# A change to a kernel

A Trainium2 kernel in Tile for eight cores. Each change is traced through the code before it is run; then its result is given, and at the end why.

## The inputs

From the reference program:

~~~python
D_MODEL = 2048
BATCH = 1
SEQ = 256
DEPTH = 1
GLA_HEADS = 4
GLA_KEY_DIM = D_MODEL // 2
GLA_VALUE_DIM = D_MODEL
GLA_HEAD_K = GLA_KEY_DIM // GLA_HEADS
GLA_HEAD_V = GLA_VALUE_DIM // GLA_HEADS
GK_RANK = 16
GATE_LOGIT_NORMALIZER = 16.0
CHUNK = 64
CONV_WIDTH = D_MODEL
CONV_K = 3
FFN_HIDDEN = ((8 * D_MODEL + 3 * 256 - 1) // (3 * 256)) * 256
EPS = 1e-6
IN_SPLITS = [
    GLA_KEY_DIM,
    GLA_KEY_DIM,
    GLA_VALUE_DIM,
    GLA_VALUE_DIM,
    GK_RANK,
    CONV_WIDTH,
    CONV_WIDTH,
    CONV_WIDTH,
    D_MODEL,
    D_MODEL,
]
IN_COLS = int(sum(IN_SPLITS))
SPLIT_IDX = [int(i) for i in np.cumsum(IN_SPLITS)[:-1]]
kernel_name = "hybrid_gla_shortconv_gated_merge"
_drawn_inputs = setup_float32
def setup_float32(seed: int = 0) -> dict:
    key = jax.random.key(0)
    ks = jax.random.split(key, 12)
    f32 = jnp.float32
    nrm = lambda k, shape, scale: jax.random.normal(k, shape, f32) * scale
    return {
        "x": nrm(ks[0], (BATCH, SEQ, D_MODEL), 1.0),
        "mix_norm_w": 1.0 + nrm(ks[1], (DEPTH, D_MODEL), 0.02),
        "w_in": nrm(ks[2], (DEPTH, D_MODEL, IN_COLS), D_MODEL ** -0.5),
        "w_gk_up": nrm(ks[3], (DEPTH, GK_RANK, GLA_KEY_DIM), GK_RANK ** -0.5),
        "b_gk_up": nrm(ks[4], (DEPTH, GLA_KEY_DIM), 0.1),
        "gla_norm_w": 1.0 + nrm(ks[5], (DEPTH, GLA_HEAD_V), 0.02),
        "conv_w": nrm(ks[6], (DEPTH, CONV_K, CONV_WIDTH), CONV_K ** -0.5),
        "w_out": nrm(ks[7], (DEPTH, D_MODEL, D_MODEL), D_MODEL ** -0.5),
        "ffn_norm_w": 1.0 + nrm(ks[8], (DEPTH, D_MODEL), 0.02),
        "w_gate_up": nrm(ks[9], (DEPTH, D_MODEL, 2 * FFN_HIDDEN), D_MODEL ** -0.5),
        "w_down": nrm(ks[10], (DEPTH, FFN_HIDDEN, D_MODEL), FFN_HIDDEN ** -0.5),
        "final_norm_w": 1.0 + nrm(ks[11], (D_MODEL,), 0.02),
    }
def setup_float32(seed=0):
    import zlib
    import numpy as np
    out = dict(_drawn_inputs(seed))
    spreads = {}
    factors = {'b_gk_up': 4.433, 'gla_norm_w': 8.0, 'ffn_norm_w': 4.424, 'final_norm_w': 2.909}
    for name, (base, spread) in spreads.items():
        noise = np.random.default_rng([zlib.crc32(name.encode()), seed]).standard_normal(out[name].shape)
        drawn = base * np.exp(spread * noise) if base else spread * noise
        out[name] = __import__('jax').numpy.asarray(drawn.astype(out[name].dtype))
    for name, factor in factors.items():
        out[name] = (out[name] * factor).astype(out[name].dtype)
    return out
def setup_inputs():
    return {k: jnp.asarray(v).astype(jnp.bfloat16) for k, v in setup_float32(0).items()}
~~~

## The kernel

This version passes the check below.

~~~python
import numpy as np
import concourse.bass as bass
from concourse import mybir
from concourse.libnrt import PhysicalAddress, get_dma_mask_from_physical, logical_to_physical_core_id
from concourse.masks import make_identity
BF = mybir.dt.bfloat16
F32 = mybir.dt.float32
AF = mybir.ActivationFunctionType
ALU = mybir.AluOpType
ET = mybir.EngineType
EPS = 1e-6
ALL8 = ("core_a", "core_b", "hbm")
def input_shard_spec():
    return {
        "b_gk_up": (None, ("core_a", "core_b")),
        "w_gk_up": (None, None, ("core_a", "core_b")),
        "conv_w": (None, None, ALL8),
        "ffn_norm_w": (None, ALL8),
        "gla_norm_w": (None, "hbm"),
        "final_norm_w": (ALL8,),
        "w_out": (None, None, ALL8),
        "w_down": (None, None, ALL8),
    }
def kernel(tc, ins, outs):
    nc = tc.nc
    out = outs[0]
    x, w_in, w_gu = ins["x"], ins["w_in"], ins["w_gate_up"]
    RG = [list(range(8))]
    mm, act, dve, pool_e, sp = nc.tensor.matmul, nc.scalar.activation, nc.vector, nc.gpsimd, nc.sync
    SYNC = mybir.DependencyInfo(mybir.DependencyClass.Sync, mybir.DependencyReason.DATA)
    sb_cm = tc.sbuf_pool(name="sb", bufs=1)
    ps_cm = tc.psum_pool(name="ps", bufs=1)
    with sb_cm as sb, ps_cm as ps:
        def T(shape, dt, name, tag=None):
            return sb.tile(shape, dt, name=name, tag=tag or name)
        def acc(shape, dt=F32, name="acc"):
            return ps.tile(shape, dt, name=name, tag="acc", bufs=5)
        def sm(shape, dt=F32, name="sm"):
            return ps.tile(shape, dt, name=name, tag="sm", bufs=3)
        scr = T([128, 2, 256], BF, "scr")
        gkr = T([128, 256], BF, "gkr")
        ssr = T([128, 256], BF, "ssr")
        mr0 = T([128, 8, 2, 128], BF, "mr0")
        mr1 = [T([128, 8, 128], BF, f"mr1{b}") for b in range(2)]
        hr = T([128, 2, 2, 8, 128], BF, "hr")
        hsr = T([128, 256], BF, "hsr")
        ar = [T([128, 8, 256], BF, f"ar{c}") for c in range(6)]
        FW = (256, 192, 64)
        fr0 = T([128, 8, 136], F32, "fr0")
        fr1 = T([128, 8, 144], F32, "fr1")
        c1, c2 = 8 + FW[1] // 2, 8 + 128
        fr = [fr0[:, :, 0:129], fr1[:, :, 7:c1], fr1[:, :, c1:c2 + 1]]
        shared = [scr, gkr, ssr, mr0, *mr1, hr, hsr, *ar, fr0, fr1]
        NS = 14
        with tc.collective(replica_groups=RG, shared_outs=[s[0:64] if s is ar[5] else s[:] for s in shared], sems=NS) as cc, \
                tc.manual_schedule(engines={ET.PE, ET.Activation, ET.DVE, ET.SP, ET.Pool}):
            sems = list(cc.sems)
            def bcast(dst, src, pat):
                s = sems.pop(0)
                inc = cc.remote_dma_broadcast_einops(dst, src, remote_sem=s, repeat=pat)
                cc.wait_inc(s, inc, acquire=[dst])
            class Several:
                def __init__(self):
                    self.s, self.inc, self.dsts = sems.pop(0), 0, []
                def send(self, dst, src, pat):
                    self.inc += cc.remote_dma_broadcast_einops(dst, src, remote_sem=self.s, repeat=pat)
                    self.dsts.append(dst)
                def wait(self):
                    cc.wait_inc(self.s, self.inc, acquire=self.dsts)
            def sibling(dst, src):
                s = sems.pop(0)
                for arm in tc.SwitchCoreId([ET.Pool], n=256):
                    r = arm.logical % 8
                    to = logical_to_physical_core_id(arm.logical - r + (r ^ 1))
                    pa = PhysicalAddress.from_phys(to)
                    mask = get_dma_mask_from_physical(arm.pa.phys, to)
                    cc.remote_dma_fused([bass.RemoteDMATransfer(
                        dma_engine_mask=mask, srcs=[src], dsts=[bass.Dst(dst, rid=pa.rid, pnc=pa.pnc, write_sem=s.sem)])])
                cc.wait_inc(s, 16, acquire=[dst])
            warm = T([128, 256], BF, "warm")
            dve.memset(warm[:], 0.0)
            wps = acc([128, 256], F32, "wps")
            for i in range(12):
                mm(wps[:], lhsT=warm[:, 0:128], rhs=warm[:], start=True, stop=True)
            X = [T([128, 2048], BF, f"x{t}") for t in range(2)]
            xs = [[X[t][:, h * 1024:(h + 1) * 1024] for h in range(2)] for t in range(2)]
            crow = T([16, 128], BF, "crow")
            nc.scalar.dma_start(out=crow[:], in_=ins["mix_norm_w"][0, :].rearrange("(k p) -> k p", p=128))
            for h in range(2):
                for t in range(2):
                    (sp if h == 0 else nc.scalar).dma_start(out=xs[t][h], in_=x[0, t * 128:(t + 1) * 128, h * 1024:(h + 1) * 1024])
            nc.scalar.preload_act_table_set("natural_log_exp_and_others")
            pid = sp.partition_id()
            vpid = dve.partition_id()
            par = dve.snap(vpid % 2)
            opp = dve.snap(1 - vpid % 2)
            mycol = dve.snap(vpid * 256)
            mykk = dve.snap(vpid * 2)
            qkcol = sp.snap((pid % 2) * 1024 + (pid // 2) * 256)
            chain = []
            def wload(dst, src, depth=3, paced=True):
                d = sp.dma_start(out=dst, in_=src)
                if paced:
                    if len(chain) >= depth:
                        tc.add_manual_dep(d.ins, chain[-depth], SYNC, reason="pace")
                    chain.append(d.ins.name)
                return d.ins
            held = {}
            def hold(key, ins_):
                held.setdefault(key, []).append(ins_)
            def release(key, after):
                for i_ in held.pop(key, []):
                    tc.add_manual_dep(i_, after.ins.name, SYNC, reason="hold")
            def kview(w, k0, k1, col):
                return w[0, k0 * 128:k1 * 128, col].rearrange("(k p) n -> p k n", p=128)
            def group(name, col0, n):
                tiles = []
                for i in range(2):
                    tl = T([128, 8, n], BF, f"{name}{i}")
                    d = wload(tl[:], kview(w_in, i * 8, (i + 1) * 8, bass.ds(pid * n + col0, n)))
                    if (name, i) == ("wxc", 0):
                        hold("gk", d)
                    tiles.append(tl)
                return lambda k, a=0, b=n: tiles[k // 8][:, k % 8, a:b]
            def group1(name, col0, n):
                tl = T([128, 16, n], BF, name)
                for i in range(2):
                    wload(tl[:, i * 8:i * 8 + 8, :], kview(w_in, i * 8, (i + 1) * 8, bass.ds(pid * n + col0, n)))
                return lambda k, a=0, b=n: tl[:, k, a:b]
            wgk = T([128, 256], BF, "wgk")
            wqk = [T([128, 8, 256], BF, f"wqk{i}") for i in range(2)]
            for i in range(4):
                wload(wqk[i // 2][:, (i % 2) * 4:(i % 2) * 4 + 4, :], kview(w_in, i * 4, i * 4 + 4, bass.ds(qkcol, 256)), depth=6)
                wload(wgk[i * 16:i * 16 + 16, :], ins["w_gk_up"][0, :, :], paced=False)
            def Wqk(k, a, b):
                return wqk[k // 8][:, k % 8, a:b]
            gwo = T([128, 2, 128], BF, "gwo")
            dve.memset(gwo[:], 0.0)
            wload(gwo[:, :, 0:16], w_in[0, bass.ds(pid * 256, 256), 6144:6160].rearrange("(k p) n -> p k n", p=128), paced=False)
            wv = [T([128, 8, 256], BF, f"wv{i}") for i in range(2)]
            for i in range(4):
                wload(wv[i // 2][:, (i % 2) * 4:(i % 2) * 4 + 4, :],
                      kview(w_in, i * 4, i * 4 + 4, bass.ds(pid * 256 + 2048, 256)), depth=6)
                wload(wgk[64 + i * 16:80 + i * 16, :], ins["w_gk_up"][0, :, :], paced=False)
            pmf = T([128, 2], F32, "pmf")
            pm_np = np.zeros((8, 128, 2), np.float32)
            for r in range(8):
                for s in range(128):
                    if s % 16 < 2:
                        pm_np[r, s, 0] = float(r // 2 == s // 32)
                        pm_np[r, s, 1] = 1.0
            pm_d = nc.inline_tensor(pm_np)
            wload(pmf[:], pm_d[bass.ds(pid, 1), :, :].rearrange("a s n -> (a s) n"), paced=False)
            Wxc = group("wxc", 10256, 256)
            Wgc = group("wgc", 8208, 256)
            Wmb = group("wmb", 14352, 256)
            Wgb = group("wgb", 6160, 256)
            Wma = group1("wma", 12304, 256)
            Wg = group1("wg", 4096, 256)
            wo = [T([128, 8, 256], BF, f"wo{i}", tag=f"wv{i}") for i in range(2)]
            for k0, k1 in ((0, 4), (4, 8), (8, 16)):
                d = wload(wo[k0 // 8][:, k0 % 8:k0 % 8 + k1 - k0, :], kview(ins["w_out"], k0, k1, slice(0, 256)), depth=4)
                if k0 == 4:
                    hold("sss", d)
            gp0 = [T([128, 8, 384], BF, f"gp0{i}", tag=f"wxc{i}") for i in range(2)]
            up0 = [T([128, 8, 384], BF, f"up0{i}", tag=f"wgc{i}") for i in range(2)]
            for i in range(4):
                wload(gp0[i // 2][:, (i % 2) * 4:(i % 2) * 4 + 4, :],
                          kview(w_gu, i * 4, i * 4 + 4, bass.ds(pid * 704, 384)))
            for k0, k1, key in ((0, 2, None), (2, 4, "mg0"), (4, 8, "mg10"), (8, 10, "mg11"), (10, 12, "hr0"), (12, 16, "hr1")):
                d = wload(up0[k0 // 8][:, k0 % 8:k0 % 8 + k1 - k0, :],
                          kview(w_gu, k0, k1, bass.ds(pid * 704 + 5632, 384)), depth=4)
                if key:
                    hold(key, d)
            gu1 = [T([128, 8, 704], BF, f"gu1{i}", tag=["wma", "wg"][i]) for i in range(2)]
            for s_ in range(2):
                for i in range(2):
                    d = wload(gu1[i][:, :, s_ * 384:s_ * 384 + 320], kview(w_gu, i * 8, i * 8 + 8, bass.ds(pid * 704 + s_ * 5632 + 384, 320)))
                    if s_ == 0:
                        hold(["hr1", "hss"][i], d)
            wd = [T([128, 8 if c < 5 else 4, 256], BF, f"wd{c}", tag=["wqk0", "wqk1", "wmb0", "wmb1", "wgb0", "wgb1"][c]) for c in range(6)]
            wdv = ins["w_down"][0, :, :].rearrange("(r f) n -> f r n", r=8)
            for c in (0, 1, 5, 2, 3, 4):
                if c < 5:
                    wload(wd[c][:], wdv[c * 128:c * 128 + 128, :, :])
                else:
                    for b in range(2):
                        wload(wd[5][b * 64:b * 64 + 64, :, :], wdv[640:704, :, :].rearrange("f (a b) n -> b f a n", b=2)[b])
            fnw = ins["final_norm_w"]
            wfb = T([128, 256], BF, "wfb")
            wload(wfb[:], fnw[None, :].broadcast(0, 128) if hasattr(fnw[None, :], "broadcast") else fnw[None, :].to_broadcast([128, 256]))
            ident = T([128, 128], BF, "ident")
            make_identity(nc, ident[:])
            m01 = T([16, 1], F32, "m01")
            dve.tensor_scalar(m01[:], ident[0:16, 0:1], -1.0, None, op0=ALU.add)
            epsb = T([128, 1], F32, "epsb")
            pool_e.memset(epsb[:], EPS)
            crow2 = T([128, 128], BF, "crow2")
            dve.memset(crow2[:], 0.0)
            ones = T([128, 128], BF, "ones")
            pool_e.memset(ones[:], 1.0)
            pool_e.dma_start(out=crow2[0:2, :], in_=ins["b_gk_up"][0, :].rearrange("(k p) -> k p", p=128))
            pool_e.dma_start(out=crow2[2:4, :], in_=ins["gla_norm_w"][0, :].rearrange("(k p) -> k p", p=128))
            pool_e.dma_start(out=crow2[4:10, :], in_=ins["conv_w"][0, :, :].rearrange("j (k p) -> (j k) p", p=128))
            pool_e.dma_start(out=crow2[10:12, :], in_=ins["ffn_norm_w"][0, :].rearrange("(k p) -> k p", p=128))
            zeros = T([128, 256], F32, "zeros")
            pool_e.memset(zeros[:], 0.0)
            cps = sm([128, 16], BF, "cps")
            nc.tensor.transpose(cps[:], crow[:, :], ident[0:16, 0:16])
            cw = T([128, 16], F32, "cw")
            dve.tensor_copy(cw[:], cps[:])
            pm = [T([128, 128], BF, f"pm{i}") for i in range(2)]
            xTa = T([128, 16, 256], BF, "xT")
            xT = [xTa[:, h * 8:h * 8 + 8, :] for h in range(2)]
            xTn = [T([128, 8, 256], BF, f"xTn{h}") for h in range(2)]
            ss = [[T([128, 1], F32, f"ss{t}{h}") for h in range(2)] for t in range(2)]
            junk = T([128, 1024], BF, "junk")
            junk2 = T([128, 1024], BF, "junk2")
            rs = [T([128, 1], F32, f"rs{t}") for t in range(2)]
            def rstd_of(dst, tmp, a, n):
                act(tmp, a, AF.Ln, scale=1.0 / n, bias=epsb[:])
                act(dst, tmp, AF.Exp, scale=-0.5)
            XE0 = ((0, 0, 4, False), (1, 0, 4, False), (0, 4, 4, False), (1, 4, 2, True), (1, 6, 2, False))
            XE1 = ((0, 0, 8, True), (1, 0, 4, False), (1, 4, 4, False))
            for h in range(2):
                tps = []
                for t in range(2):
                    tp = acc([128, 8, 128], BF, "tpx")
                    for k in range(8):
                        nc.tensor.transpose(tp[:, k, :], X[t][:, h * 1024 + k * 128:h * 1024 + (k + 1) * 128], ident[:])
                    tps.append(tp)
                for t, k, n, on_act in (XE0, XE1)[h]:
                    if on_act:
                        for j in range(k, k + n):
                            act(xT[h][:, j, t * 128:(t + 1) * 128], tps[t][:, j, :], AF.Copy, scale=cw[:, h * 8 + j:h * 8 + j + 1])
                    else:
                        dve.tensor_tensor(xT[h][:, k:k + n, t * 128:(t + 1) * 128], tps[t][:, k:k + n, :],
                                          cw[:, h * 8 + k:h * 8 + k + n, None].to_broadcast([128, n, 128]), op=ALU.mult)
            xown = T([128, 2, 256], BF, "xown")
            dve.tensor_copy(xown[:], xTa[:, bass.ds(mykk, 2), :])
            def squares(h):
                act(junk[:], xs[0][h], AF.Square, accum_out=ss[0][h][:])
                dve.scalar_tensor_tensor(junk2[:], xs[1][h], 1.0, xs[1][h], op0=ALU.mult, op1=ALU.mult,
                                         accum_out=ss[1][h][:])
            squares(0)
            dgh = [T([128, 128], BF, f"dgh{t}") for t in range(2)]
            dgl = [T([128, 128], BF, f"dgl{t}") for t in range(2)]
            def xk(k, a=0, b=256):
                return xTn[k // 8][:, k % 8, a:b]
            def xr(k, a=0, b=256):
                return xT[k // 8][:, k % 8, a:b]
            def colmm(W, a, n=128, t0=0, t1=256, name="pc", xf=None, mid=None):
                p = acc([128, t1 - t0], F32, name)
                for k in range(16):
                    mm(p[:n, :], lhsT=W(k, a, a + n), rhs=(xf or xk)(k, t0, t1), start=(k == 0), stop=(k == 15))
                    if mid and k == 7:
                        mid()
                return p
            def halves(W, name, xf, mid={}):
                p = [acc([128, 256], F32, f"{name}{b}") for b in range(2)]
                n = 0
                for h, b in ((0, 0), (0, 1), (1, 0), (1, 1)):
                    for k in range(h * 8, h * 8 + 8):
                        mm(p[b][:], lhsT=W(k, b * 128, b * 128 + 128), rhs=xf(k), start=(k == 0), stop=(k == 15))
                        n += 1
                        if n in mid:
                            mid[n]()
                return p
            pqk = [acc([128, 256], F32, f"pqk{b}") for b in range(2)]
            for i in range(4):
                for b in range(2):
                    for k in range(i * 4, i * 4 + 4):
                        mm(pqk[b][:], lhsT=Wqk(k, b * 128, b * 128 + 128), rhs=xr(k), start=(k == 0), stop=(k == 15))
                    if (i, b) == (3, 0):
                        pgk = sm([128, 256], F32, "pgk")
                        for k in range(2):
                            mm(pgk[:], lhsT=gwo[:, k, :], rhs=xown[:, k, :], start=(k == 0), stop=(k == 1))
                        gkp = T([16, 256], BF, "gkp")
                        release("gk", act(gkp[:], pgk[0:16, :], AF.Copy))
                        bcast(gkr[:], gkp[:], "R p f -> S (R p) f")
                        squares(1)
            rtmp = [T([128, 1], F32, f"rtmp{t}") for t in range(2)]
            for t in range(2):
                dve.tensor_tensor(rtmp[t][:], ss[t][0][:], ss[t][1][:], op=ALU.add)
            for t in range(2):
                act(rtmp[t][:], rtmp[t][:], AF.Ln, scale=1.0 / 2048, bias=epsb[:])
            for t in range(2):
                act(rs[t][:], rtmp[t][:], AF.Exp, scale=-0.5)
            for t in range(2):
                dve.tensor_scalar(dgh[t][:], ident[:], rs[t][:], None, op0=ALU.mult)
            for t in range(2):
                dve.scalar_tensor_tensor(dgl[t][:], ident[:], rs[t][:], dgh[t][:], op0=ALU.mult, op1=ALU.subtract)
            gkn = T([128, 256], BF, "gkn")
            def rms_rows():
                rbp = sm([128, 256], F32, "rbp")
                for t in range(2):
                    mm(rbp[:, t * 128:(t + 1) * 128], lhsT=ones[:], rhs=dgh[t][:], start=True, stop=False)
                    mm(rbp[:, t * 128:(t + 1) * 128], lhsT=ones[:], rhs=dgl[t][:], start=False, stop=True)
                rb = T([128, 256], F32, "rb")
                act(rb[:], rbp[:], AF.Copy)
                dve.tensor_tensor(gkn[:], gkr[:], rb[:], op=ALU.mult)
                qk = T([128, 2, 256], BF, "qk")
                for b in range(2):
                    dve.tensor_tensor(qk[:, b, :], pqk[b][:], rb[:], op=ALU.mult)
                sibling(scr[:], qk[:])
                return rb, qk
            psv = [acc([128, 256], F32, f"psv{t}") for t in range(2)]
            for q_ in range(4):
                if q_ == 3:
                    rb, qk = rms_rows()
                for t in range(2):
                    for k in range(q_ * 4, q_ * 4 + 4):
                        mm(psv[t][:], lhsT=xr(k, t * 128, t * 128 + 128), rhs=wv[k // 8][:, k % 8, :], start=(k == 0), stop=(k == 15))
            pool_e.tensor_tensor(xTn[1][:], xT[1], rb[:, None, :].to_broadcast([128, 8, 256]), op=ALU.mult)
            vt = []
            for t in range(2):
                v = T([128, 256], BF, f"v{t}")
                act(v[:], psv[t][:], AF.Copy, scale=rs[t][:])
                vt.append(v)
            dve.tensor_tensor(xTn[0][:], xT[0], rb[:, None, :].to_broadcast([128, 8, 256]), op=ALU.mult)
            xo = T([128, 2, 256], BF, "xo")
            for t in range(2):
                dve.tensor_copy(xo[:, t, :], X[t][:, bass.ds(mycol, 256)])
            cps2 = sm([128, 128], BF, "cps2")
            cw2 = T([128, 12], F32, "cw2")
            psgk = sm([128, 2, 256], F32, "psgk")
            def gk_t():
                nc.tensor.transpose(cps2[:], crow2[:, :], ident[:])
                act(cw2[:], cps2[:, 0:12], AF.Copy)
            def gk_mm():
                for d in range(2):
                    mm(psgk[:, d, :], lhsT=wgk[:, d * 128:(d + 1) * 128], rhs=gkn[:], start=True, stop=True)
            pxc = halves(Wxc, "pxc", xr, {4: gk_t, 8: gk_mm})
            xc = []
            za = [T([128, 256], F32, f"za{d}") for d in range(2)]
            zm = [T([128, 256], F32, f"zm{d}") for d in range(2)]
            B = [T([128, 256], F32, f"B{d}") for d in range(2)]
            E = T([128, 2, 2, 256], F32, "E")
            pM = T([128, 2], F32, "pM")
            gM = T([128, 2], F32, "gM")
            nb = T([128, 2, 2, 2], F32, "nb")
            for d in range(2):
                act(za[d][:], psgk[:, d, :], AF.Abs, bias=cw2[:, d:d + 1])
            for d in range(2):
                dve.tensor_scalar(zm[d][:], psgk[:, d, :], cw2[:, d:d + 1], 0.0, op0=ALU.add, op1=ALU.min)
            for d in range(2):
                act(za[d][:], za[d][:], AF.Exp, scale=-1.0)
                act(za[d][:], za[d][:], AF.Ln, bias=1.0)
            def mids(d):
                Bm = B[d][:].rearrange("p (c f) -> p c f", c=2)[:, :, 63]
                dve.tensor_scalar(nb[:, 0, d, :], Bm, -1.0 / 16, float(np.log(1.0 / 16)), op0=ALU.mult, op1=ALU.add)
                dve.tensor_scalar(nb[:, 1, d, :], Bm, 1.0 / 16, None, op0=ALU.mult)
                dve.tensor_tensor(pM[:, d:d + 1], B[d][:, 191:192], B[d][:, 63:64], op=ALU.subtract)
            for d in range(2):
                dve.tensor_tensor(zm[d][:], zm[d][:], za[d][:], op=ALU.subtract)
                if d == 1:
                    mids(0)
                dve.tensor_tensor_scan(B[d][:], zm[d][:], zeros[:], 0.0, op0=ALU.add, op1=ALU.add)
            mids(1)
            for d in range(2):
                for s_, sg_ in ((0, 1.0), (1, -1.0)):
                    for c in range(2):
                        act(E[:, s_, d, c * 128:c * 128 + 128], B[d][:, c * 128:c * 128 + 128], AF.Exp, scale=sg_ / 16,
                            bias=nb[:, s_, d, c:c + 1])
                act(gM[:, d:d + 1], pM[:, d:d + 1], AF.Exp, scale=1.0 / 16)
            for b in range(2):
                tt = T([128, 256], F32, f"xc{b}")
                dve.tensor_tensor(tt[:], pxc[b][:], rb[:], op=ALU.mult)
                xc.append(tt)
            u = []
            cv = []
            pgc = halves(Wgc, "pgc", xk)
            def conv(b):
                c1 = T([128, 256], F32, f"cv{b}")
                w0, w1, w2 = (cw2[:, 4 + 2 * j + b:5 + 2 * j + b] for j in range(3))
                dve.tensor_scalar(c1[:], u[b][:], w2, None, op0=ALU.mult)
                dve.scalar_tensor_tensor(c1[:, 1:], u[b][:, :255], w1, c1[:, 1:], op0=ALU.mult, op1=ALU.add)
                dve.scalar_tensor_tensor(c1[:, 2:], u[b][:, :254], w0, c1[:, 2:], op0=ALU.mult, op1=ALU.add)
                cv.append(c1)
            def u_mult():
                for b in range(2):
                    uu = T([128, 256], F32, f"u{b}")
                    dve.tensor_tensor(uu[:], pgc[b][:], xc[b][:], op=ALU.mult)
                    u.append(uu)
            qkd = T([128, 2, 2, 256], BF, "qkd")
            ke = T([128, 2, 128], BF, "ke")
            for i in range(2):
                pool_e.tensor_scalar(pm[i][:], ones[:], pmf[:, i:i + 1], None, op0=ALU.mult)
            for src, slot in ((qk, par), (scr, opp)):
                dve.tensor_tensor(qkd[:, bass.ds(slot, 1), :, :].rearrange("p a d f -> p (a d f)"),
                                  src[:].rearrange("p d f -> p (d f)"),
                                  E[:, bass.ds(slot, 1), :, :].rearrange("p a d f -> p (a d f)"), op=ALU.mult)
            qd, kd = qkd[:, 0], qkd[:, 1]
            for d in range(2):
                dve.tensor_scalar(ke[:, d, :], kd[:, d, 0:128], gM[:, d:d + 1], None, op0=ALU.mult)
            u_mult()
            tmb = []
            psc = sm([128, 384], F32, "psc")
            S = T([128, 384], BF, "S")
            S2 = T([128, 2, 128], BF, "S2")
            def scores():
                for j, (kt, ks, qs) in enumerate(((kd, 0, 0), (kd, 128, 128), (ke, 0, 128))):
                    for d in range(2):
                        mm(psc[:, j * 128:(j + 1) * 128], lhsT=kt[:, d, ks:ks + 128], rhs=qd[:, d, qs:qs + 128],
                           start=(d == 0), stop=(d == 1))
                dve.tensor_copy(S[:], psc[:])
                pool_e.affine_select(S2[:], S[:, 0:256].rearrange("p (a f) -> p a f", a=2), pattern=[[0, 2], [1, 128]],
                                     compare_op=ALU.is_ge, fill=0.0, base=0, channel_multiplier=-1)
                conv(0)
                conv(1)
            pmb = halves(Wmb, "pmb", xk, {16: scores})
            for b in range(2):
                tt = T([128, 256], F32, f"tmb{b}", tag=f"zm{b}")
                act(tt[:], pmb[b][:], AF.Copy)
                tmb.append(tt)
            pso = sm([128, 2, 256], F32, "pso")
            sqo = T([128, 2, 256], BF, "sqo", tag="qk")
            osb = T([128, 2, 256], F32, "osb", tag="junk")
            pss = sm([128, 256], F32, "pss")
            sss = T([16, 256], BF, "sss")
            def hi_lo(dst, p):
                hi = T([16, 256], BF, "hi")
                act(hi[:], p[0:16, :], AF.Copy)
                return dve.scalar_tensor_tensor(dst[:], hi[:], m01[:], p[0:16, :], op0=ALU.mult, op1=ALU.add)
            sqs = T([128, 256], BF, "sqs")
            def out_mm():
                for b in range(2):
                    bs = slice(b * 128, b * 128 + 128)
                    mm(pso[:, b, 0:128], lhsT=vt[0][:, bs], rhs=S2[:, 0, :], start=True, stop=True)
                    mm(pso[:, b, 128:256], lhsT=vt[0][:, bs], rhs=S[:, 256:384], start=True, stop=False)
                    mm(pso[:, b, 128:256], lhsT=vt[1][:, bs], rhs=S2[:, 1, :], start=False, stop=True)
                act(sqo[:], pso[:], AF.Square)
                act(osb[:], pso[:], AF.Copy)
                dve.tensor_tensor(sqs[:], sqo[:, 0, :], sqo[:, 1, :], op=ALU.add)
            def sum_mm():
                mm(pss[:], lhsT=ones[:], rhs=sqs[:], start=True, stop=True)
                release("sss", hi_lo(sss, pss))
                bcast(ssr[:], sss[:], "R p f -> S (R p) f")
            out_mm()
            pgb = halves(Wgb, "pgb", xk, {10: sum_mm})
            yb = []
            for b in range(2):
                y = T([128, 256], F32, f"yb{b}", tag=f"B{b}")
                dve.tensor_tensor(y[:], pgb[b][:], cv[b][:], op=ALU.mult)
                yb.append(y)
            ya = []
            def gla_norm():
                prs = sm([128, 256], F32, "prs")
                mm(prs[:], lhsT=pm[0][:], rhs=ssr[:], start=True, stop=True)
                ro = T([128, 256], F32, "ro", tag="rb")
                rstd_of(ro[:], ro[:], prs[:], 512)
                nc.scalar.preload_act_table_set("silu_and_others")
                for b in range(2):
                    y = T([128, 256], F32, f"ya{b}", tag=f"xc{b}")
                    dve.scalar_tensor_tensor(y[:], osb[:, b, :], cw2[:, 2 + b:3 + b], ro[:], op0=ALU.mult, op1=ALU.mult)
                    ya.append(y)
            pxo = sm([128, 2, 256], BF, "pxo")
            for t in range(2):
                for b in range(2):
                    nc.tensor.transpose(pxo[:, b, t * 128:(t + 1) * 128], xo[:, t, b * 128:(b + 1) * 128], ident[:])
            xoT = T([128, 2, 256], F32, "xoT", tag="junk2")
            dve.tensor_copy(xoT[:], pxo[:])
            xwT = [T([128, 256], F32, f"xwT{b}", tag=f"za{b}") for b in range(2)]
            wf5 = T([128, 2], F32, "wf5")
            dve.tensor_scalar(wf5[:], cw2[:, 10:12], 0.5, None, op0=ALU.mult)
            for b in range(2):
                dve.tensor_scalar(xwT[b][:], xoT[:, b, :], cw2[:, 10 + b:11 + b], None, op0=ALU.mult)
            mg0 = T([128, 2, 128], BF, "mg0")
            mg1 = [T([128, 128], BF, f"mg1{b}") for b in range(2)]
            def ma_act(b, t, p):
                ta = T([128, 128], F32, f"ta{b}{t}", tag=f"ta{b}")
                act(ta[:], p[:], AF.Tanh, scale=0.5)
                return ta
            def ma_ya(b, t, ta):
                dve.scalar_tensor_tensor(ta[:], ta[:], 1.0, ya[b][:, t * 128:t * 128 + 128], op0=ALU.add, op1=ALU.mult)
            def g_mm(b, t):
                p = colmm(Wg, b * 128, t0=t * 128, t1=t * 128 + 128, name="pg")
                sg = T([128, 128], F32, f"sg{b}{t}", tag=f"sg{b}")
                act(sg[:], p[:], AF.Silu)
                return sg
            def merge(b, t, ta, sg, dst):
                dve.tensor_tensor(ta[:], ta[:], sg[:], op=ALU.mult)
                return dve.tensor_tensor(dst, ta[:], yb[b][:, t * 128:t * 128 + 128], op=ALU.add)
            pma = [colmm(Wma, 0, t0=0, t1=128, name="pma", mid=gla_norm)]
            pma.append(colmm(Wma, 128, t0=0, t1=128, name="pma"))
            tas = [ma_act(b, 0, pma[b]) for b in range(2)]
            for b in range(2):
                act(tmb[b][:], tmb[b][:], AF.Tanh, scale=0.5)
            for b in range(2):
                ma_ya(b, 0, tas[b])
            for b in range(2):
                dve.scalar_tensor_tensor(yb[b][:], tmb[b][:], 1.0, yb[b][:], op0=ALU.add, op1=ALU.mult)
            for b in range(2):
                sg = g_mm(b, 0)
                last = merge(b, 0, tas[b], sg, mg0[:, b, :])
            release("mg0", last)
            bcast(mr0[:], mg0[:], "R p b f -> S p R b f")
            for b in range(2):
                ta = ma_act(b, 1, colmm(Wma, b * 128, t0=128, t1=256, name="pma"))
                ma_ya(b, 1, ta)
                sg = g_mm(b, 1)
                release(f"mg1{b}", merge(b, 1, ta, sg, mg1[b][:]))
                bcast(mr1[b][:], mg1[b][:], "R p f -> S p R f")
            nc.scalar.preload_act_table_set("natural_log_exp_and_others")
            hs = [T([128, 2, 128], BF, f"hs{t}") for t in range(2)]
            h1a = T([128, 2, 2, 128], F32, "h1", tag="xT")
            h1 = [h1a[:, t] for t in range(2)]
            ab = [T([128, 2, 128], BF, f"ab{t}") for t in range(2)]
            hsq = T([128, 2, 256], BF, "hsq")
            def wout_mm(p, t, db, bs, first, last):
                n = 0
                for b in bs:
                    for r in range(8):
                        rhs = mr0[:, r, b, :] if t == 0 else mr1[b][:, r, :]
                        mm(p[:], lhsT=wo[r // 4][:, (r * 2 + b) % 8, db * 128:db * 128 + 128], rhs=rhs,
                           start=(first and n == 0), stop=(last and n == 8 * len(bs) - 1))
                        n += 1
            hr1s = None
            def wout_evac(t, db, p):
                tsl = slice(t * 128, t * 128 + 128)
                d = dve.scalar_tensor_tensor(hs[t][:, db, :], p[:], wf5[:, db:db + 1], xwT[db][:, tsl], op0=ALU.mult, op1=ALU.add)
                a = act(ab[t][:, db, :], p[:], AF.Copy, scale=0.5)
                dve.scalar_tensor_tensor(h1[t][:, db, :], p[:], 0.5, xoT[:, db, tsl], op0=ALU.mult, op1=ALU.add)
                if t == 0:
                    bcast(hr[:, 0, db], hs[0][:, db, :], "R p f -> S p R f")
                else:
                    hr1s.send(hr[:, 1, db], hs[1][:, db, :], "R p f -> S p R f")
                if db == 1:
                    release(f"hr{t}", a if t == 0 else d)
            def wout_post(t):
                act(hsq[:, :, t * 128:t * 128 + 128], h1[t], AF.Square)
            ph = [acc([128, 128], F32, f"ph{b}") for b in range(2)]
            for db in range(2):
                wout_mm(ph[db], 0, db, (0, 1), True, True)
                wout_evac(0, db, ph[db])
            wout_post(0)
            hr1s = Several()
            ph1 = [acc([128, 128], F32, f"ph{b}") for b in range(2)]
            for db in range(2):
                wout_mm(ph1[db], 1, db, (0,), True, False)
            for db in range(2):
                wout_mm(ph1[db], 1, db, (1,), False, True)
                wout_evac(1, db, ph1[db])
            hr1s.wait()
            wout_post(1)
            hqs = T([128, 256], BF, "hqs")
            dve.tensor_tensor(hqs[:], hsq[:, 0, :], hsq[:, 1, :], op=ALU.add)
            hss = T([16, 256], BF, "hss")
            def hsum():
                p = sm([128, 256], F32, "phs")
                mm(p[:], lhsT=ones[:], rhs=hqs[:], start=True, stop=True)
                hi_lo(hss, p)
                bcast(hsr[:], hss[:], "R p f -> S (R p) f")
            h1n = [T([128, 256], F32, f"h1n{t}", tag=f"u{t}") for t in range(2)]
            rhx = T([128, 258], F32, "rhx")
            rt = [rhx[:, 256 + t:257 + t] for t in range(2)]
            def hnat(t):
                p = sm([128, 256], BF, "phn")
                for db in range(2):
                    nc.tensor.transpose(p[:, db * 128:(db + 1) * 128], ab[t][:, db, :], ident[:])
                return dve.tensor_tensor(h1n[t][:], p[:], xo[:, t, :], op=ALU.add)
            def hrstd():
                p = sm([128, 260], F32, "prh")
                mm(p[:, 0:256], lhsT=pm[1][:], rhs=hsr[:], start=True, stop=True)
                for t in range(2):
                    mm(p[:, 256 + t:257 + t], lhsT=hsr[:, t * 128:t * 128 + 128], rhs=pm[1][:, 0:1], start=True, stop=True)
                rstd_of(rhx[:], rhx[:], p[:, 0:258], 2048)
                nc.scalar.preload_act_table_set("silu_and_others")
            def gw(c, k):
                return gp0[k // 8][:, k % 8, c * 128:c * 128 + 128] if c < 3 else gu1[k // 8][:, k % 8, (c - 3) * 128:(c - 2) * 128]
            def uw(c, k):
                return up0[k // 8][:, k % 8, c * 128:c * 128 + 128] if c < 3 else gu1[k // 8][:, k % 8, 384 + (c - 3) * 128:384 + (c - 2) * 128]
            BK = [2 * r + b for b in range(2) for r in range(8)]
            def gu_mm(p, wf, sl, lo=0, hi=16, mid=None):
                for j in range(lo, hi):
                    k = BK[j]
                    if sl is None:
                        mm(p[:], lhsT=wf(k), rhs=hr[:, :, k % 2, k // 2, :], start=(j == 0), stop=(j == 15))
                    else:
                        mm(p[:, sl * 128:(sl + 1) * 128], lhsT=wf(k), rhs=hr[:, sl, k % 2, k // 2, :],
                           start=(j == 0), stop=(j == 15))
                    if mid and j == 7:
                        mid()
            aT = [T([128 if c < 5 else 64, 256], BF, f"aT{c}", tag=f"aT{c % 3}") for c in range(6)]
            ars = []
            def glu(c, pg, pu):
                n = 128 if c < 5 else 64
                gt = T([128, 256], F32, f"gt{c}", tag=["B0", "B1"][c % 2])
                dve.tensor_tensor(gt[:n, :], pg, rhx[:n, 0:256], op=ALU.mult)
                act(gt[:n, :], gt[:n, :], AF.Silu)
                dve.tensor_tensor(aT[c][:], gt[:n, :], pu, op=ALU.mult)
                if c in (0, 4):
                    ars.append(Several())
                ars[-1].send(ar[c][0:n], aT[c][:], "R p f -> S p R f")
                if c in (3, 5):
                    ars[-1].wait()
                if c == 5:
                    a5 = ar[5][:].rearrange("p (a b) f -> p b a f", b=2)
                    dve.tensor_copy(a5[64:128, 0], a5[0:64, 1])
            pgs = [acc([128, 256], F32, "pgg") for c in range(3)]
            for b in range(2):
                for c in range(3):
                    gu_mm(pgs[c], lambda k: gw(c, k), 0, b * 8, b * 8 + 8)
                    if (b, c) == (1, 1):
                        hsum()
                    if (b, c) == (1, 2):
                        release("hss", hnat(0))
                        hnat(1)
            for c in range(3):
                gu_mm(pgs[c], lambda k: gw(c, k), 1)
            for c in range(3):
                pu = acc([128, 256], F32, "puu")
                gu_mm(pu, lambda k: uw(c, k), None, mid=hrstd if c == 0 else None)
                glu(c, pgs[c][:], pu[:])
            for i in range(2):
                pool_e.tensor_copy(gu1[i][:, :, 320:384], gu1[i][:, :, 640:704])
            for c in range(3, 5):
                pg = acc([128, 256], F32, "pgg")
                pu = acc([128, 256], F32, "puu")
                gu_mm(pg, lambda k: gw(c, k), None)
                gu_mm(pu, lambda k: uw(c, k), None)
                glu(c, pg[:], pu[:])
            pm5 = acc([128, 256], F32, "pm5")
            gu_mm(pm5, lambda k: gu1[k // 8][:, k % 8, 256:384], None)
            glu(5, pm5[0:64, :], pm5[64:128, :])
            nc.scalar.preload_act_table_set("abs_reciprocal_sqrt_and_small")
            def down_mm(p, t, n0, n1, cs):
                for c in cs:
                    if c < 5:
                        for r in range(8):
                            mm(p[:], lhsT=ar[c][:, r, t * 128:(t + 1) * 128], rhs=wd[c][:, r, n0:n1],
                               start=(c == 0 and r == 0), stop=False)
                    else:
                        for a in range(4):
                            mm(p[:], lhsT=ar[5][:, 2 * a, t * 128:(t + 1) * 128], rhs=wd[5][:, a, n0:n1],
                               start=False, stop=(a == 3))
            def down_send(i, t, p, n0, n1):
                n = n1 - n0
                h2 = T([128, n], F32, f"h2{i}", tag=f"cv{i % 2}")
                fs = T([128, 8 + n // 2 + 1], F32, f"fs{i}")
                j3 = T([128, n], BF, f"j3{i}", tag=["S", "S2"][i % 2])
                dve.scalar_tensor_tensor(h2[:], p[:], rt[t], h1n[t][:, n0:n1], op0=ALU.mult, op1=ALU.add)
                sq, f0 = (7, 7) if i == 1 else (8 + n // 2, 8)
                act(j3[:], h2[:], AF.Square, accum_out=fs[:, sq:sq + 1])
                dve.tensor_tensor(fs[:, 8:8 + n // 2].bitcast(BF), h2[:], wfb[:, n0:n1], op=ALU.mult)
                if i == 0:
                    bcast(fr[i], fs[:, f0:f0 + n // 2 + 1], "R p f -> S p R f")
                else:
                    if i == 1:
                        frs.append(Several())
                    frs[0].send(fr[i], fs[:, f0:f0 + n // 2 + 1], "R p f -> S p R f")
                    if i == 2:
                        frs[0].wait()
            frs = []
            fsum = [T([128, 1], F32, f"fsum{t}") for t in range(2)]
            def rsum(t):
                src = fr1[:, :, 7:c2 + 1:c2 - 7] if t else fr0[:, :, 128:129]
                return dve.tensor_reduce(fsum[t][:], src, axis=mybir.AxisListType.XY, op=ALU.add)
            def frv(t, r0, r1):
                return (fr1 if t else fr0)[:].bitcast(BF)[:, r0:r1, 16 * t:16 * t + 256]
            def rows(t, a, b):
                return out[0, t * 128:(t + 1) * 128, :].rearrange("p (r f) -> p r f", r=8)[:, :, a:b]
            n1 = FW[1]
            pd0 = acc([128, 256], F32, "pd0")
            pda = acc([128, n1], F32, "pda")
            pdb = acc([128, 256 - n1], F32, "pdb")
            down_mm(pd0, 0, 0, 256, range(4))
            down_mm(pda, 1, 0, n1, range(2))
            down_mm(pd0, 0, 0, 256, (4, 5))
            down_send(0, 0, pd0, 0, 256)
            down_mm(pda, 1, 0, n1, range(2, 6))
            ot0 = T([128, 8, 256], BF, "ot0", tag="wma")
            ot1 = T([128, 8, 256], BF, "ot1", tag="wg")
            def store(eng, t, ot, r0, r1):
                return eng.dma_start(out=out[0, t * 128:t * 128 + 128, r0 * 256:r1 * 256], in_=ot[:, r0:r1, :].rearrange("p r f -> p (r f)"))
            down_send(1, 1, pda, 0, n1)
            down_mm(pdb, 1, n1, 256, range(6))
            rsum(0)
            rf0 = T([128, 1], F32, "rf0")
            act(rf0[:], fsum[0][:], AF.Abs_reciprocal_sqrt, scale=1.0 / 2048, bias=epsb[:])
            down_send(2, 1, pdb, n1, 256)
            dve.tensor_scalar(ot0[:], frv(0, 0, 8), rf0[:], None, op0=ALU.mult)
            store(sp, 0, ot0, 0, 8)
            rsum(1)
            rf1 = T([128, 1], F32, "rf1")
            act(rf1[:], fsum[1][:], AF.Abs_reciprocal_sqrt, scale=1.0 / 2048, bias=epsb[:])
            act(ot1[:, 6:8, :], frv(1, 6, 8), AF.Copy, scale=rf1[:])
            for r0, r1 in ((0, 2), (2, 6)):
                dve.tensor_scalar(ot1[:, r0:r1, :], frv(1, r0, r1), rf1[:], None, op0=ALU.mult)
                store(sp, 1, ot1, r0, r1)
            store(nc.scalar, 1, ot1, 6, 8)
~~~

## The check

Each version is built for the chip and then run in the instruction-level simulator with its race detector on. The run must end, and the outputs must be finite and agree with the reference within bounds. A version can fail by a data race, a semaphore race, a deadlock, NaN or inf, wrong values, a read of memory that it has not written, or a refusal by the build. The simulator fills memory that was never written with NaN and refuses most reads of bytes that still belong to an earlier tile. Tile gives a tile its slot at its first write; tiles of one tag take their slots in the order in which the code first writes them, while other ready work may be reordered; a deadlock over slots is found when the kernel is built.

## Change 1, to the kernel above

~~~diff
--- before.py
+++ after.py
@@ -131,7 +131,10 @@
             wqk = [T([128, 8, 256], BF, f"wqk{i}") for i in range(2)]
             for i in range(4):
                 wload(wqk[i // 2][:, (i % 2) * 4:(i % 2) * 4 + 4, :], kview(w_in, i * 4, i * 4 + 4, bass.ds(qkcol, 256)), depth=6)
-                wload(wgk[i * 16:i * 16 + 16, :], ins["w_gk_up"][0, :, :], paced=False)
+                if i == 1:
+                    wload(wgk[0:32, :].rearrange("(r k) n -> r k n", r=2), ins["w_gk_up"][0:1, :, :].to_broadcast([2, 16, 256]), paced=False)
+                elif i > 1:
+                    wload(wgk[i * 16:i * 16 + 16, :], ins["w_gk_up"][0, :, :], paced=False)
             def Wqk(k, a, b):
                 return wqk[k // 8][:, k % 8, a:b]
             gwo = T([128, 2, 128], BF, "gwo")
@@ -678,14 +681,16 @@
             rsum(0)
             rf0 = T([128, 1], F32, "rf0")
             act(rf0[:], fsum[0][:], AF.Abs_reciprocal_sqrt, scale=1.0 / 2048, bias=epsb[:])
+            dve.tensor_scalar(ot0[:, 0:2], frv(0, 0, 2), rf0[:], None, op0=ALU.mult)
+            act(ot0[:, 2:4], frv(0, 2, 4), AF.Copy, scale=rf0[:])
             down_send(2, 1, pdb, n1, 256)
-            dve.tensor_scalar(ot0[:], frv(0, 0, 8), rf0[:], None, op0=ALU.mult)
+            dve.tensor_scalar(ot0[:, 4:8], frv(0, 4, 8), rf0[:], None, op0=ALU.mult)
             store(sp, 0, ot0, 0, 8)
             rsum(1)
             rf1 = T([128, 1], F32, "rf1")
             act(rf1[:], fsum[1][:], AF.Abs_reciprocal_sqrt, scale=1.0 / 2048, bias=epsb[:])
             act(ot1[:, 6:8, :], frv(1, 6, 8), AF.Copy, scale=rf1[:])
-            for r0, r1 in ((0, 2), (2, 6)):
+            for r0, r1 in ((0, 2), (2, 4), (4, 6)):
                 dve.tensor_scalar(ot1[:, r0:r1, :], frv(1, r0, r1), rf1[:], None, op0=ALU.mult)
                 store(sp, 1, ot1, r0, r1)
             store(nc.scalar, 1, ot1, 6, 8)
~~~

### Trace

1. Hunks in order.
 - Hunk 1, `wgk` loads: trip i=0 loses its load. Trip i=1 writes `wgk[0:32, :]` viewed as `[2, 16, 256]` from a source repeated twice. Trips 2 and 3 are unchanged.
 - Hunk 2a, the tail: `ot0[:, 0:2]` on VectorE and `ot0[:, 2:4]` on ScalarE move ahead of `down_send(2, ...)`; `ot0[:, 4:8]` follows it. Touched: `fr0`, `rf0`, and tag `wma`.
 - Hunk 2b: the `ot1` ranges become (0,2), (2,4), (4,6), with one store each.

2. Row coverage of `wgk`. Intended rows are 0..31 at i=1, 32..47 at i=2 and 48..63 at i=3. The later loop writes `wgk[64 + i * 16:80 + i * 16, :]`, which is 64..127. The union is 128 rows if the new view addresses rows 0..31. The reader is `mm(psgk[:, d, :], lhsT=wgk[:, d * 128:(d + 1) * 128], ...)`, which contracts over all 128 partitions, so every row matters.

3. Source of the new load. `w_gk_up` is `[1, 16, 1024]`, sharded on its last axis by core_a and core_b to 256 columns. `[0:1, :, :].to_broadcast([2, 16, 256])` matches `[2, 16, 256]`. A repeated source is allowed for this load, whose source `w_gk_up` is in DRAM; a repeated destination would be barred. The destination names each intended row once.

4. Destination of the new load. The flat row is 256 bf16 elements. `"(r k) n -> r k n", r=2` gives dims r: step 16 rows, count 2; k: step 1 row, count 16; n: step 1, count 256. Does a non-leading dim step partitions? Yes, k does. The Trainium skill's DMA page says that such an SBUF-side pattern takes its partition from dim 0 only, applying later steps inside that partition's row.

5. Running that rule: r=0 starts at partition 0 and r=1 at partition 16. For k=1 the offset is 512 bytes along the same partition, already past the 512-byte row of `wgk`; k=15 reaches 7680 bytes. Rows 1..15 and 17..31 would receive nothing, while partitions 0 and 16 of neighbouring tiles would be overwritten. The exemption for a destination walked through a DGE shape register is not shown to apply to this plain `sp.dma_start`.

6. Does other code use this form? The nearby blocked loads split DRAM only: `kview` rearranges `w`, and `wd[5][b * 64:b * 64 + 64, :, :]` keeps partitions in dim 0. `bcast(gkr[:], gkp[:], "R p f -> S (R p) f")` passes a plain two-dimensional destination. Thus nothing printed exercises a partition split on an SBUF DMA operand. The DMA page says the form builds and runs on the chip; whether this builder refuses it or models it flat is not printed.

7. Tail order. `rf0` is written by ScalarE after `rsum(0)` reads `fr0`. The new VectorE and ScalarE operations read `rf0` as `[128, 1]`, a tracked dependency. Does waiting here delay a send that `rf0` needs? `fr0` fills from `bcast(fr[0], ...)` in `down_send(0, ...)`, issued earlier on every core. `rsum(0)` already sat ahead of `down_send(2, ...)`. No cycle arises.

8. Bytes read: `fr[0]` is `fr0[:, :, 0:129]`, so `frv(0, 2, 4)` takes the first 256 bf16 of slots 2 and 3, carried by 128 floats. Both operands are `[128, 2, 256]` in SBUF, with Copy on ScalarE and a pointer scale. Copy is in every table set, so the preloaded set serves. `down_send(2, ...)` sends into `fr1`, never `fr0`.

9. Coverage of `ot0`: 0:2, 2:4 and 4:8 make eight slots before `store(sp, 0, ot0, 0, 8)`. The two engines write disjoint slots. The first write takes tag `wma` after `gu1[0]`, whose readers are the gate/up matmuls and the Pool copy; none depends on the tail. That suspicion closes.

10. Coverage of `ot1`: VectorE writes 0:2, 2:4 and 4:6; ScalarE writes 6:8. Each SP store reads the range just written, and the destination columns 0..511, 512..1023 and 1024..1535 are disjoint.

11. Weighing. The tail is sound on the lines shown. The finding is the `wgk` destination, whose second dim steps partitions. It breaks the DMA rule on every schedule. A refusal of that operand would come first, at build; if accepted and modelled as the chip does it, `gk_mm` would read unwritten rows. A flat model would give the intended rows and pass. The forecast is a refusal, with real doubt about the builder.

Verdict before the run: the build refuses it (chance of passing: 38 in 100).

### Result

The version read memory that it had not written, or went out of bounds.

~~~text
concourse.bass_interp.WorkerFailure: Worker process crashed during simulation: 1 (exit code 1), 2 (exit code 1), 3 (exit code 1), 4 (exit code 1), 5 (exit code 1), 6 (exit code 1), 7 (exit code 1), 8 (exit code 1)
Worker 1 raised ValueError: wgk_149: access pattern [[4096, 2], [1, 4096]] at element offset 0, with 2-byte elements, spans bytes [0, 8192) of each partition, counted from the tensor's first byte there, but the tensor's bytes there are [0, 512). On trn2 a run past the end does not wrap into the next partition: it lands on whatever is allocated after the tensor in the same one. Keep the access inside the tensor, or allocate one tensor that covers the whole range
(The other workers' errors are in this exception's `raised`, and on stderr.)
~~~

## Trying a fix

Step 5 found it. The message's `[[4096, 2], [1, 4096]]` is its two replicas, 16 rows of 256 elements apart, with the 16 rows folded into 4096 elements: 8192 bytes against 512 in `wgk`. The repair must give each replica a destination whose partitions are dim 0 alone.

~~~diff
--- before.py
+++ after.py
@@ -133,5 +133,6 @@
                 wload(wqk[i // 2][:, (i % 2) * 4:(i % 2) * 4 + 4, :], kview(w_in, i * 4, i * 4 + 4, bass.ds(qkcol, 256)), depth=6)
                 if i == 1:
-                    wload(wgk[0:32, :].rearrange("(r k) n -> r k n", r=2), ins["w_gk_up"][0:1, :, :].to_broadcast([2, 16, 256]), paced=False)
+                    for r in range(2):
+                        wload(wgk[r * 16:r * 16 + 16, :], ins["w_gk_up"][0, :, :], paced=False)
                 elif i > 1:
                     wload(wgk[i * 16:i * 16 + 16, :], ins["w_gk_up"][0, :, :], paced=False)
~~~

Trip 1 now fills rows 0 to 15 and 16 to 31 with the two-dimensional form that trips 2 and 3 use, so all 128 rows are written inside the tensor. The deferral from trip 0 stays, and the number of loads returns to that of the passing kernel. The remaining risk is a fault in the tail that the crash hid; its slots, scalars and stores are covered and tracked, so a pass is expected. Chance of passing: 94 in 100.

The patched version passed the check.

The run confirms that with rows 0 to 15 and 16 to 31 loaded apart the version passes, tail hunk included; the patched version was not run on a chip. The patch cures the fault: each destination keeps its partitions in dim 0. It gives up the merged load, so there are four `wgk` loads in that loop again, but the move from trip 0 to trip 1 stays. No other place to mend shows.

## Why change 1 failed

The rule that decides the case is in the message and in the Trainium skill's DMA page: an SBUF operand of a DMA takes its partition from dim 0 only, and a run past the row's end stays in that partition.

Before the change each trip loaded `wgk[i * 16:i * 16 + 16, :]`, with all 16 partitions in dim 0 and one row of 256 elements in each.

A run on a chip would go wrong too: the page reports that such a pattern builds, runs and puts the data in unrelated SBUF bytes. Rows 1 to 15 and 17 to 31 of `wgk` would then lack their weights.

The trace in hindsight. Steps 4 and 5 found the cause, and their byte offsets hold: k=15 starts at byte 7680 and its row of 512 bytes ends at 8192.

Step 11 chose the wrong kind of failure: "A refusal of that operand would come first, at build". No printed line shows a build check of this operand. The DMA page, which step 6 itself cites for "the form builds and runs on the chip", pointed away from a refusal by the build. The result line groups an access out of bounds with a read of unwritten memory, which the check lists separately from a refusal. Step 11's other branch, in which `gk_mm` would read unwritten rows, was not what stopped the run either: the message rejects the access pattern on `wgk` itself.

Step 11's flat model, under which the version passes, contradicts the dim-0 rule quoted in step 4, and it is the only branch there that ends in a pass.

Steps 7 to 10 on the tail are supported by the patched version, which leaves those lines in place and passed.

To carry over. When a DMA's SBUF side is reshaped so that partitions are split over two dims and the whole rows fold into one run, as in the message's `[1, 4096]`, multiply out the bytes that the later dims cover and compare them with the tensor's row; an overrun that builds is an access out of bounds, so do not forecast a build refusal of such a folded run unless a printed rule gives one.
